# A change to a kernel

A Trainium2 kernel in Tile. Each change is traced through the code before it is run; then its result is given, and at the end why.

## The reference

~~~python
import math
import jax, jax.numpy as jnp
from jax import lax
import numpy as np
D_MODEL = 1024
BATCH = 1
SEQ = 1024
DEPTH = 1
N_MIXERS = 2
NORM_EPS = 1e-6
GLA_HEADS = 4
GLA_DK = D_MODEL // 2
GLA_DV = D_MODEL
GLA_DK_HEAD = GLA_DK // GLA_HEADS
GLA_DV_HEAD = GLA_DV // GLA_HEADS
GLA_RANK = 16
GLA_TAU = 16.0
GLA_CHUNK = 64
GLA_IN = 2 * GLA_DK + GLA_DV + GLA_RANK + GLA_DV
DSW_HEADS = 16
DSW_HEAD_DIM = D_MODEL // DSW_HEADS
DSW_WIDTH = DSW_HEADS * DSW_HEAD_DIM
DSW_GROUPS = ((128, 1), (512, 4), (2048, 16))
N_GROUPS = len(DSW_GROUPS)
DSW_IN = N_GROUPS * 3 * DSW_WIDTH + DSW_WIDTH
REL_BUCKETS = 32
REL_MAX_DIST = 2048
kernel_name = "hybrid_gla_dilated_swa_adaln"
def rmsnorm(x, g):
    x32 = x.astype(jnp.float32)
    y = x32 * lax.rsqrt(jnp.mean(x32 * x32, axis=-1, keepdims=True) + NORM_EPS)
    return y.astype(x.dtype) * g
def t5_causal_bucket(n):
    max_exact = REL_BUCKETS // 2
    nf = np.maximum(n, 1).astype(np.float32)
    large = max_exact + (np.log(nf / max_exact) / math.log(REL_MAX_DIST / max_exact)
                         * (REL_BUCKETS - max_exact)).astype(np.int32)
    large = np.minimum(large, REL_BUCKETS - 1)
    return np.where(n < max_exact, n, large).astype(np.int32)
def gla_mixer(h, w_in, w_alpha, b_alpha, norm_g, w_out):
    B, S, _ = h.shape
    H, dk, dv, C = GLA_HEADS, GLA_DK_HEAD, GLA_DV_HEAD, GLA_CHUNK
    nc = S // C
    proj = h @ w_in
    q, k, v, g_lr, r = jnp.split(
        proj, [GLA_DK, 2 * GLA_DK, 2 * GLA_DK + GLA_DV, 2 * GLA_DK + GLA_DV + GLA_RANK], axis=-1)
    log_a = jax.nn.log_sigmoid((g_lr @ w_alpha + b_alpha).astype(jnp.float32)) / GLA_TAU
    def chunks(t, d):
        return t.astype(jnp.float32).reshape(B, nc, C, H, d).transpose(0, 3, 1, 2, 4)
    q = chunks(q, dk) * (dk ** -0.5)
    k = chunks(k, dk)
    v = chunks(v, dv)
    b = jnp.cumsum(chunks(log_a, dk), axis=3)
    mid = b[:, :, :, C // 2:C // 2 + 1]
    a_intra = jnp.einsum('bhnid,bhnjd->bhnij', q * jnp.exp(b - mid), k * jnp.exp(mid - b))
    causal = jnp.tril(jnp.ones((C, C), dtype=bool))
    a_intra = jnp.where(causal, a_intra, 0.0)
    o = jnp.einsum('bhnij,bhnje->bhnie', a_intra, v)
    b_last = b[:, :, :, -1:]
    kv = jnp.einsum('bhnjd,bhnje->bhnde', k * jnp.exp(b_last - b), v)
    decay = jnp.exp(b_last[:, :, :, 0])
    def step(state, inp):
        dec, kv_n = inp
        return dec[..., None] * state + kv_n, state
    _, states = lax.scan(step, jnp.zeros((B, H, dk, dv), jnp.float32),
                         (decay.transpose(2, 0, 1, 3), kv.transpose(2, 0, 1, 3, 4)))
    o = o + jnp.einsum('bhnid,nbhde->bhnie', q * jnp.exp(b), states)
    o = o.transpose(0, 2, 3, 1, 4).reshape(B, S, H, dv)
    o = rmsnorm(o, norm_g)
    o = o.reshape(B, S, GLA_DV).astype(h.dtype) * jax.nn.silu(r)
    return o @ w_out
def dilated_group_attn(q, k, v, rel_bias, window, dil):
    B, S, H, Dh = q.shape
    span = window // dil
    L = S // dil
    nb = -(-L // span)
    Lp = nb * span
    def to_sub(t):
        t = t.reshape(B, L, dil, H, Dh).transpose(0, 2, 3, 1, 4)
        return jnp.pad(t, ((0, 0), (0, 0), (0, 0), (0, Lp - L), (0, 0)))
    def banded(t):
        tp = jnp.pad(to_sub(t), ((0, 0), (0, 0), (0, 0), (span, 0), (0, 0)))
        prev = tp[:, :, :, :Lp].reshape(B, dil, H, nb, span, Dh)
        cur = tp[:, :, :, span:].reshape(B, dil, H, nb, span, Dh)
        return jnp.concatenate([prev, cur], axis=-2)
    qs = to_sub(q).reshape(B, dil, H, nb, span, Dh)
    kb, vb = banded(k), banded(v)
    qi = np.arange(span)[:, None]
    kj = np.arange(2 * span)[None, :]
    steps = qi + span - kj
    in_window = (steps >= 0) & (steps <= span)
    bucket = t5_causal_bucket(np.clip(steps, 0, span) * dil)
    bias = rel_bias[bucket].transpose(2, 0, 1).astype(jnp.float32)
    first_block = (np.arange(nb) == 0)[:, None, None]
    mask = in_window[None] & (~first_block | (kj >= span)[None])
    logits = jnp.einsum('bdhnqe,bdhnke->bdhnqk', qs, kb).astype(jnp.float32) * (Dh ** -0.5)
    logits = jnp.where(mask, logits + bias[:, None], -jnp.inf)
    lse = jax.nn.logsumexp(logits, axis=-1)
    p = jnp.exp(logits - lse[..., None])
    o = jnp.einsum('bdhnqk,bdhnke->bdhnqe', p.astype(vb.dtype), vb)
    o = o.reshape(B, dil, H, Lp, Dh)[:, :, :, :L].transpose(0, 3, 1, 2, 4).reshape(B, S, H, Dh)
    lse = lse.reshape(B, dil, H, Lp)[:, :, :, :L].transpose(0, 3, 1, 2).reshape(B, S, H)
    return o, lse
def dilated_mixer(h, w_in, w_out, rel_bias):
    B, S, _ = h.shape
    proj = h @ w_in
    qkv = proj[..., :N_GROUPS * 3 * DSW_WIDTH].reshape(B, S, N_GROUPS, 3, DSW_HEADS, DSW_HEAD_DIM)
    gate = proj[..., N_GROUPS * 3 * DSW_WIDTH:]
    outs, lses = [], []
    for g, (window, dil) in enumerate(DSW_GROUPS):
        o, lse = dilated_group_attn(qkv[:, :, g, 0], qkv[:, :, g, 1], qkv[:, :, g, 2],
                                    rel_bias, window, dil)
        outs.append(o)
        lses.append(lse)
    w = jax.nn.softmax(jnp.stack(lses, axis=0), axis=0)
    o = jnp.sum(w[..., None] * jnp.stack(outs, axis=0).astype(jnp.float32), axis=0)
    o = o.reshape(B, S, DSW_WIDTH).astype(h.dtype) * jax.nn.silu(gate)
    return o @ w_out
def setup_inputs(seed: int = 0) -> dict:
    key = jax.random.key(seed)
    ks = jax.random.split(key, 16)
    n_gla = (DEPTH + N_MIXERS - 1) // N_MIXERS
    n_dsw = DEPTH // N_MIXERS
    nrm = jax.random.normal
    f32 = jnp.float32
    return {
        "x": nrm(ks[0], (BATCH, SEQ, D_MODEL), f32),
        "c": nrm(ks[1], (BATCH, D_MODEL), f32),
        "ada_w": nrm(ks[2], (DEPTH, D_MODEL, 3 * D_MODEL), f32) * D_MODEL ** -0.5,
        "ada_b": nrm(ks[3], (DEPTH, 3 * D_MODEL), f32) * 0.02,
        "norm_g": 1.0 + 0.05 * nrm(ks[4], (DEPTH, D_MODEL), f32),
        "gla_w_in": nrm(ks[5], (n_gla, D_MODEL, GLA_IN), f32) * D_MODEL ** -0.5,
        "gla_w_alpha": nrm(ks[6], (n_gla, GLA_RANK, GLA_DK), f32) * GLA_RANK ** -0.5,
        "gla_b_alpha": nrm(ks[7], (n_gla, GLA_DK), f32) * 0.1,
        "gla_norm_g": 1.0 + 0.05 * nrm(ks[8], (n_gla, GLA_DV_HEAD), f32),
        "gla_w_out": nrm(ks[9], (n_gla, GLA_DV, D_MODEL), f32) * GLA_DV ** -0.5,
        "dsw_w_in": nrm(ks[10], (n_dsw, D_MODEL, DSW_IN), f32) * D_MODEL ** -0.5,
        "dsw_w_out": nrm(ks[11], (n_dsw, DSW_WIDTH, D_MODEL), f32) * DSW_WIDTH ** -0.5,
        "rel_bias": nrm(ks[12], (REL_BUCKETS, DSW_HEADS), f32) * 0.5,
        "final_g": 1.0 + 0.05 * nrm(ks[13], (D_MODEL,), f32),
    }
def reference(x, c, ada_w, ada_b, norm_g, gla_w_in, gla_w_alpha, gla_b_alpha, gla_norm_g,
              gla_w_out, dsw_w_in, dsw_w_out, rel_bias, final_g):
    c_act = jax.nn.silu(c)
    for i in range(DEPTH):
        mod = c_act @ ada_w[i] + ada_b[i]
        shift, scale, gate = jnp.split(mod, 3, axis=-1)
        h = rmsnorm(x, norm_g[i]) * (1.0 + scale[:, None]) + shift[:, None]
        j = i // N_MIXERS
        if i % N_MIXERS == 0:
            y = gla_mixer(h, gla_w_in[j], gla_w_alpha[j], gla_b_alpha[j], gla_norm_g[j], gla_w_out[j])
        else:
            y = dilated_mixer(h, dsw_w_in[j], dsw_w_out[j], rel_bias)
        x = x + gate[:, None] * y
    return rmsnorm(x, final_g)
_drawn_inputs = setup_inputs
def setup_inputs(seed=0):
    import zlib
    import numpy as np
    out = dict(_drawn_inputs(seed))
    spreads = {}
    factors = {}
    for name, (base, spread) in spreads.items():
        noise = np.random.default_rng([zlib.crc32(name.encode()), seed]).standard_normal(out[name].shape)
        drawn = base * np.exp(spread * noise) if base else spread * noise
        out[name] = __import__('jax').numpy.asarray(drawn.astype(out[name].dtype))
    for name, factor in factors.items():
        out[name] = (out[name] * factor).astype(out[name].dtype)
    return out
~~~

## The kernel

This version passes the check below. Parts that the changes do not touch are left out, as marked.

~~~python
import math
import concourse.bass as bass
import concourse.tile as tile
from concourse import mybir
from concourse._compat import with_exitstack
F32 = mybir.dt.float32
F32R = mybir.dt.float32r
U8 = mybir.dt.uint8
AF = mybir.ActivationFunctionType
ALU = mybir.AluOpType
D = 1024
NT = 8
NH = 4
EPS = 1e-6
QS = 128 ** -0.5
LAG = 4
WARM = 8
TICK = 3.4133
SILU = "silu_and_others"
LNEXP = "natural_log_exp_and_others"
class Program:
    LAT = {"pe": 0.19, "act": 0.15, "dve": 0.13, "pool": 0.12, "sync": 0.95, "dma": 0.95}
    P = {"off": 8.0, "pad": 3.0}
    def __init__(self, nc):
        self.eng = {"pe": nc.tensor, "act": nc.scalar, "dve": nc.vector, "pool": nc.gpsimd, "sync": nc.sync}
        self.ops, self.acc, self.prev, self.last, self.dead = [], {}, {}, {}, set()
        self.pe_time = 0.0
        self.first_loads = True
    def engine(self, name):
        return _Engine(self, name)
    def tile(self, pool, tag, shape, dt, name):
        t = pool.tile(shape, dt, name=name, tag=tag)
        k = t.tensor.name
        self.prev[k] = self.last.get((id(pool), tag))
        self.last[id(pool), tag] = k
        self.acc[k] = []
        return t
    def region(self, ap):
        k = ap.tensor.name
        if k not in self.acc:
            return None
        (ps, n), free = ap.ap[0], ap.ap[1:]
        cols = 1
        for st, m in reversed(free):
            if st:
                cols = (1 << m) - 1 if (st, cols) == (1, 1) else sum(cols << (st * i) for i in range(m))
        return k, ap.offset // ps, ap.offset // ps + n, cols << (ap.offset % ps)
    def cost(self, e, m, out, ins, kw):
        n = 1
        for d in out.shape[1:]:
            n *= d
        psum = any(a.space == bass.MemoryType.PSUM for a in ins + [out])
        if m == "dma_start":
            return n * out.shape[0] * 4 / 360e3
        if e == "pe":
            if m == "transpose":
                return 0.11
            k = 1 if ins[0].dtype == F32R else 4
            return 0.003 + n * k / 2400 if n > 1 else 0.214
        if e == "act":
            return (0.05 if psum else 0.09) + n / 1200 + (0.1 if "accum_out" in kw else 0) + \
                (0.095 * sum(hasattr(kw.get(a, 0), "tensor") for a in ("scale", "bias")))
        if e == "dve":
            fast = m in ("tensor_copy", "tensor_scalar", "memset") and not psum
            return (0.13 if "scalar" in m else 0.068) + n * (0.52 if fast else 1.042) / 1000
        if m != "tensor_tensor":
            return 0.08 + n * 0.8 / 1000
        return 0.46 if kw.get("op") == ALU.pow else 0.11 + n * 2.1 / 1000
    def add(self, e, m, args, kw):
        aps = [a for a in list(args) + list(kw.values()) if hasattr(a, "tensor")]
        i = len(self.ops)
        out, ins = aps[0], aps[1:]
        op = dict(i=i, e=e, m=m, call=(args, kw), cost=self.cost(e, m, out, ins, kw), pred={}, pos=self.pe_time, rank=None)
        if m == "dma_start" and self.first_loads:
            op["rank"] = i - 1e6
        wr = [out] + ([kw["accum_out"]] if "accum_out" in kw else [])
        rd = [a for a in ins if not any(a is w for w in wr)]
        for w, group in ((True, wr), (False, rd)):
            for ap in group:
                r = self.region(ap)
                if r is None:
                    continue
                k = r[0]
                for j, jw, q in self.acc[k]:
                    if j == i:
                        continue
                    bank = ap.space == bass.MemoryType.PSUM and self.ops[j]["e"] != e
                    hit = (w or jw) and q[1] < r[2] and r[1] < q[2] and q[3] & r[3]
                    if bank or hit:
                        op["pred"][j] = True
                assert k not in self.dead, (k, m)
                if self.prev[k]:
                    self.dead.add(self.prev[k])
                    for j, _, _ in self.acc[self.prev[k]]:
                        op["pred"][j] = True
                self.acc[k].append((i, w, r))
        if e == "pe":
            self.pe_time += op["cost"]
        self.ops.append(op)
    def schedule(self):
# ... lines 101 to 105 left out
        def lat(a, b):
            if a["m"] == "dma_start":
                return self.LAT["dma"]
            return 0.0 if a["e"] == "pe" and b["e"] == "pe" else self.LAT[a["e"]]
        for o in reversed(ops):
            lst = o["pos"] if o["e"] == "pe" else o["pos"] + self.P["off"]
            for j in succ[o["i"]]:
                lst = min(lst, ops[j]["lst"] - lat(o, ops[j]) - o["cost"])
            o["lst"], o["key"] = lst, lst if o["rank"] is None else o["rank"]
        left = [len(o["pred"]) for o in ops]
        ready = [0.0] * len(ops)
        avail = {e: [] for e in self.eng}
        free = {e: 0.7 for e in self.eng}
        free["pe"] = -9.0
        dma_free = ring = 0.0
        done = [0.0] * 8
        cols, table = {}, SILU
        for o in ops:
            if not left[o["i"]]:
                avail[o["e"]].append(o["i"])
        order = []
        ranked = [o["i"] for o in ops if o["rank"] is not None and o["e"] == "sync"]
        ranked = [-1] + ranked[::-1]
        while True:
            best = None
            for e, a in avail.items():
                a = [i for i in a if e != "sync" or ops[i]["rank"] is None or i == ranked[-1]]
                if a:
                    t = max(free[e], min(ready[i] for i in a))
                    if best is None or t < best[0]:
                        best = (t, e, a)
            if best is None:
                break
            t, e, a = best
# ... lines 140 to 144 left out
            if o["m"] == "dma_start":
                t = max(t, done[-8])
                ring = max(ring, t) + 0.475
                free[e] = ring if e == "sync" else t + 0.06
                dma_free = end = max(dma_free, ring + 0.65) + o["cost"]
                done.append(end + self.LAT["dma"])
            else:
                c = o["cost"]
                if e == "pe":
                    tick = int(t / TICK)
                    cols[tick] = cols.get(tick, 0) + c * 2400
                    if cols.get(tick - 1, 0) < 3072:
                        c *= 2
                if e == "act":
                    f = o["call"][0][2]
                    want = SILU if f == AF.Silu else LNEXP if f in (AF.Exp, AF.Ln) else table
                    o["load"] = want if want != table else None
                    c += 1.28 if want != table else 0
                    table = want
                free[e] = end = t + c
            o["t"] = t
            order.append(o)
            for j in succ[i]:
                ready[j] = max(ready[j], end + lat(o, ops[j]))
                left[j] -= 1
                if not left[j]:
                    avail[ops[j]["e"]].append(j)
        assert len(order) == len(ops)
        return order
    def issue(self):
        for o in self.schedule():
            if o.get("load"):
                self.eng["act"].preload_act_table_set(o["load"])
            getattr(self.eng[o["e"]], o["m"])(*o["call"][0], **o["call"][1])
class _Engine:
    def __init__(self, prog, name):
        self.prog, self.name = prog, name
    def __getattr__(self, m):
        return lambda *args, **kw: self.prog.add(self.name, m, args, kw)
@with_exitstack
def gla_block(ctx, tc, x, c, ada_w, ada_b, norm_g, w_in, w_alpha, b_alpha, gn_g, w_out, final_g, out):
# ... lines 186 to 188 left out
    sb = ctx.enter_context(tc.tile_pool(name="sb", bufs=1))
    ps = ctx.enter_context(tc.tile_pool(name="ps", bufs=1, space=bass.MemoryType.PSUM))
    ctx.enter_context(tc.manual_schedule())
    cnt = [0]
    def T(tag, shape, dt=F32):
        cnt[0] += 1
        return prog.tile(sb, tag, shape, dt, f"{tag}_{cnt[0]}")
    def P(tag, shape=(128, 512)):
        cnt[0] += 1
        return prog.tile(ps, "p" + tag, list(shape), F32, f"p{tag}_{cnt[0]}")
    def f(ap):
        return ap.bitcast(F32)
    x, ada_w, ada_b, w_in, w_out = x[0], ada_w[0], ada_b[0], w_in[0], w_out[0]
    xt = x.rearrange("(t p) d -> t p d", p=128)
    ot = out[0].rearrange("(t p) d -> t p d", p=128)
    ada4 = ada_w.rearrange("(k p) (s c) -> p k s c", p=128, s=3)
    wink = w_in.rearrange("(k p) c -> k p c", p=128)
    winp = w_in.rearrange("(k p) c -> p k c", p=128)
    woutk = w_out.rearrange("(k p) c -> k p c", p=128)
    nc.scalar.preload_act_table_set(SILU)
    rows = T("rows", [32, 128])
    sync.dma_start(rows[0:8, :], c[0].rearrange("(a b) -> a b", b=128))
    act.dma_start(rows[8:16, :], norm_g[0].rearrange("(a b) -> a b", b=128))
    act.dma_start(rows[16:32, :], ada_b[0:2048].rearrange("(a b) -> a b", b=128))
    XS, ADA, WRAW = {}, {}, {}
    def load_x(t):
        XS[t] = T(f"x{t % 4}", [128, D])
        sync.dma_start(XS[t], xt[t])
    def load_ada(kt, j):
        a = T(f"qk{j + 2 * (kt % 2)}1", [128, 4, 2, 128])
        ADA[kt, j] = a
        for s in range(2):
            sync.dma_start(a[:, :, s, :], ada4[:, 4 * j:4 * j + 4, s, kt * 128:(kt + 1) * 128])
    def load_w(kt):
        for i in range(2):
            WRAW[kt, i] = T(f"raw{2 * (kt % 2) + i}", [128, 512])
            sync.dma_start(WRAW[kt, i], wink[kt, :, 512 * i:512 * i + 512])
    load_ada(0, 0)
    load_x(0)
    load_x(1)
    load_ada(0, 1)
    load_w(0)
    load_x(2)
    load_x(3)
    ident = T("ident", [128, 128])
    pool.memset(ident, 1.0)
    pool.affine_select(ident, ident, pattern=[[1, 128]], base=0, channel_multiplier=-1,
                       compare_op=ALU.is_equal, fill=0.0)
    ones = T("ones", [128, 128])
    dve.memset(ones, 1.0)
    mh = T("mh", [128, 4])
    dve.memset(mh, -0.5)
    cols = T("cols", [128, 32])
    cact = T("cact", [128, 8])
    bsc1 = T("bsc1", [128, 8])
    scol = T("scol", [128, 8])
# ... lines 245 to 247 left out
    def small_cols():
        ptr = P("tr")
        pe.transpose(ptr[:, 0:32], rows, ident[:32, :32])
        dve.tensor_copy(cols, ptr[:, 0:32])
        act.activation(cact, cols[:, 0:8], AF.Silu)
        dve.tensor_scalar(bsc1, cols[:, 24:32], 1.0, None, op0=ALU.add)
    rows2 = T("D3", [6, 128])
    cols2 = T("cols2", [128, 6])
    gcol = cols2[:, 0:2]
    bcol = cols2[:, 2:6]
    def small_cols2():
        ptr = P("md")
        pe.transpose(ptr[:, 0:6], rows2, ident[:6, :6])
        dve.tensor_copy(cols2, ptr[:, 0:6])
    def rms_sq(t):
        jk = T("hl7" if t < 4 else "G", [128, D])
        act.activation(jk, XS[t], AF.Square, accum_out=ss[:, t:t + 1])
    def rms_sc(t):
        u = ss[:, t:t + 1]
        dve.tensor_scalar(u, u, 1.0 / D, EPS, op0=ALU.mult, op1=ALU.add)
        pool.tensor_tensor(rst[:, t:t + 1], u, mh[:, 0:1], op=ALU.pow)
        r = rst[:, t:t + 1]
        if t in (2, 3):
            dve.tensor_scalar(XS[t][:, 0:128], XS[t][:, 0:128], r, None, op0=ALU.mult)
            act.activation(XS[t][:, 128:D], XS[t][:, 128:D], AF.Copy, scale=r)
        else:
            dve.tensor_scalar(XS[t], XS[t], r, None, op0=ALU.mult)
    ACC = {}
    KPE = {0: 4}
    def mod_acc(kt, j):
        if j == 0:
            ACC[kt] = [T(n, [128, 256]) for n in (("Sf0", "rs"), ("Sf1", "v4"))[kt % 2]]
        k0 = KPE.get(kt, 0)
        for kk in range(max(k0, 4 * j), 4 * j + 4):
            a = ADA[kt, j][:, kk % 4].rearrange("p s c -> p (s c)")
            acc = ACC[kt][kk % 2]
            if kk < k0 + 2:
                dve.tensor_scalar(acc, a, cact[:, kk:kk + 1], None, op0=ALU.mult)
            else:
                dve.scalar_tensor_tensor(acc, a, cact[:, kk:kk + 1], acc, op0=ALU.mult, op1=ALU.add)
        if j == 1 and not k0:
            dve.tensor_tensor(ACC[kt][0], ACC[kt][0], ACC[kt][1], op=ALU.add)
    def mod_mm(kt):
        pm = P("md")
        acc, k0 = ACC[kt], KPE.get(kt, 0)
        for kk in range(k0):
            for s in range(2):
                pe.matmul(pm[:, s:s + 1], ADA[kt, 0][:, kk, s, :], cact[:, kk:kk + 1],
                          start=kk == s == 0, stop=False)
        for i in range(2 if k0 else 1):
            for s in range(2):
                pe.matmul(pm[:, s:s + 1], acc[i][:, 128 * s:128 * s + 128], ones[:, 0:1],
                          start=k0 == i == s == 0, stop=s == 1 and (i == 1 or not k0))
        dve.tensor_tensor(tcol[:, kt:kt + 1], pm[:, 0:1], cols[:, 16 + kt:17 + kt], op=ALU.add)
        dve.scalar_tensor_tensor(scol[:, kt:kt + 1], pm[:, 1:2], bsc1[:, kt:kt + 1],
                                 cols[:, 8 + kt:9 + kt], op0=ALU.add, op1=ALU.mult)
    HH, HL = {}, {}
    HP = {}
    def h_tr(kt, half, bank, part=(0, 4)):
        p = HP[kt, half, part[0]] = P(bank)
        for i in range(*part):
            pe.transpose(p[:, i * 128:(i + 1) * 128], XS[4 * half + i][:, kt * 128:(kt + 1) * 128], ident)
    def h_hi(kt, half, part=(0, 4)):
        if half == part[0] == 0:
            HH[kt] = T(f"hh{kt}", [128, D], F32R)
            HL[kt] = T(f"hl{kt}", [128, D], F32R)
        sc, sh = scol[:, kt:kt + 1], tcol[:, kt:kt + 1]
        c0, c1 = 128 * part[0], 128 * part[1]
        p = HP[kt, half, part[0]][:, c0:c1]
        t = HP[kt, half, part[0], "t"] = T(f"Shl{(kt + part[0] // 2) % 2}", [128, 512])[:, c0:c1]
        act.activation(HH[kt][:, 512 * half + c0:512 * half + c1], p, AF.Identity, scale=sc, bias=sh)
        act.activation(t, p, AF.Identity, scale=sc, bias=sh)
    def h_lo(kt, half, part=(0, 4)):
        hs = slice(512 * half + 128 * part[0], 512 * half + 128 * part[1])
        dve.tensor_tensor(HL[kt][:, hs], HP[kt, half, part[0], "t"], f(HH[kt][:, hs]), op=ALU.subtract)
    def h_tile(kt, half, bank):
        h_tr(kt, half, bank)
        h_hi(kt, half)
        h_lo(kt, half)
    WH, WL = {}, {}
    def w_split(kt):
        WH[kt] = T(f"wa{2 * kt}", [128, D], F32R)
        WL[kt] = T(f"wa{2 * kt + 1}", [128, D], F32R)
        for i in range(2):
            cs = slice(512 * i, 512 * i + 512)
            act.activation(WH[kt][:, cs], WRAW[kt, i], AF.Copy)
            pool.tensor_tensor(WL[kt][:, cs], WRAW[kt, i], f(WH[kt][:, cs]), op=ALU.subtract)
    PAIRS = ((0, 0), (0, 1), (1, 0))
    def proj_pass(p, kt, half, m, j):
        hs = slice(512 * half, 512 * half + 512)
        w = (WH, WL, WH)[j][kt]
        h = (HH, HH, HL)[j][kt]
        pe.matmul(p, w[:, m * 128:(m + 1) * 128], h[:, hs],
                  start=(kt == 0 and j == 0), stop=(kt == 7 and j == 2))
    QK = {}
    def evac_qk(p, m, half, eng):
        h, isk = m % 4, m // 4
        if (h, half) not in QK:
            QK[h, half] = T(f"qk{h}{half}", [128, 2, 512])
        dst = QK[h, half][:, isk, :]
        if eng == "a":
            act.activation(dst, p, AF.Copy, scale=1.0 if isk else QS)
        elif isk:
            dve.tensor_copy(dst, p)
        else:
            dve.tensor_scalar(dst, p, QS, None, op0=ALU.mult)
    WG = T("wg", [128, 8, 128], F32R)
    WA = T("WA", [128, 512], F32R)
    gw = T("ATf0", [128, 8, 16])
    zz = T("ATf1", [128, 128])
    war = T("qk30", [128, 512])
    def gate_w_load():
        sync.dma_start(rows2[0:2, :], gn_g[0].rearrange("(a b) -> a b", b=128))
        sync.dma_start(rows2[2:6, :], b_alpha[0].rearrange("(a b) -> a b", b=128))
        pool.memset(zz, 0.0)
        pool.memset(war, 0.0)
        sync.dma_start(gw, winp[:, :, 2048:2064])
        for q0 in (0, 32, 64, 96):
            sync.dma_start(war[q0:q0 + 16, :], w_alpha[0])
    def gate_w_conv():
        dve.tensor_copy(WG, zz.rearrange("p (o m) -> p o m", o=1).to_broadcast([128, 8, 128]))
        act.activation(WA, war, AF.Copy)
        for q0 in (0, 32, 96):
            act.activation(WG[:, :, q0:q0 + 16], gw, AF.Copy)
        dve.tensor_tensor(WG[:, :, 64:80], gw, f(WG[:, :, 0:16]), op=ALU.subtract)
        dve.tensor_tensor(WA[32:64, :], war[32:64, :], f(WA[32:64, :]), op=ALU.subtract)
    LO, HI = (0, 2), (2, 4)
    for t in range(4):
        rms_sq(t)
        if t == 0:
# ... lines 378 to 387 left out
    h_lo(0, 0, HI)
    load_ada(1, 0)
    load_ada(1, 1)
    load_w(1)
    w_split(0)
# ... lines 393 to 399 left out
    for kt in range(8):
        prog.pe_time += prog.P["pad"]
        if kt < 6:
            load_ada(kt + 2, 0)
            load_ada(kt + 2, 1)
            load_w(kt + 2)
        if kt == 0:
            for half in range(2):
                hs = slice(256 * half, 256 * half + 256)
                for j in range(3):
                    for m in M6:
                        pe.matmul(mp[m][:, hs], (WH, WL, WH)[j][0][:, m * 128:(m + 1) * 128],
                                  (HH, HH, HL)[j][0][:, hs], start=half == j == 0, stop=False)
                prog.pe_time += 2.0
        for j in range(3):
            for m in M6:
                if kt > 0:
                    proj_pass(mp[m], kt, 0, m, j)
            if kt < 7 and j == 0:
                mod_mm(kt + 1)
                h_tr(kt + 1, 0, "tr")
                w_split(kt + 1)
                h_hi(kt + 1, 0)
                h_lo(kt + 1, 0)
                if kt < 6:
                    mod_acc(kt + 2, 0)
                    mod_acc(kt + 2, 1)
    gate_w_load()
    small_cols2()
    gate_w_conv()
    for t in range(4, 8):
        load_x(t)
    prog.first_loads = False
    for i, m in enumerate(M6):
        evac_qk(mp[m], m, 0, "ad"[i % 2])
    for t in range(4, 8):
        rms_sq(t)
        rms_sc(t)
    G = T("G", [128, D], F32R)
    def g_mm(half, bank):
        p = P(bank)
        hs = slice(512 * half, 512 * half + 512)
        for kt in range(8):
            pe.matmul(p, WG[:, kt, :], HH[kt][:, hs], start=kt == 0, stop=False)
            pe.matmul(p, WG[:, kt, :], HL[kt][:, hs], start=False, stop=kt == 7)
        act.activation(G[:, hs], p, AF.Copy)
        dve.tensor_tensor(G[96:128, hs], p[96:128, :], f(G[96:128, hs]), op=ALU.subtract)
    for i, m in enumerate((3, 7)):
        p = P(f"m{i}")
        for kt in range(8):
            for j in range(3):
                proj_pass(p, kt, 0, m, j)
            if 8 * i + kt >= 5 and kt % 2 == 1:
                k1 = (8 * i + kt - 5) // 2
                h_tile(k1, 1, ("tr", "m4")[k1 % 2])
# ... lines 455 to 458 left out
    RING = ["x0", "x1", "x2", "x3", "wa0", "wa1", "wa2", "wa3"]
    WP, WPR = {}, {}
    def load_piece(b, kt, slot=None):
        if slot is None:
            r = T(f"raw{kt % 4}", [128, 512])
# ... lines 464 to 473 left out
    def scale_piece(b, kt):
        r = WPR[b, kt]
        dve.scalar_tensor_tensor(r, r, gcol[:, kt % 2:kt % 2 + 1],
                                 GB[:, 512 * (b - 4):512 * (b - 4) + 512], op0=ALU.mult, op1=ALU.mult)
    def conv_piece(b, kt):
        w = T(RING[kt], [128, 2, 512], F32R)
        WP[b, kt] = w
        r = WPR[b, kt]
        act.activation(w[:, 0, :], r, AF.Copy)
        eng = pool if kt in (2, 4, 6) else dve
        eng.tensor_tensor(w[:, 1, :], r, f(w[:, 0, :]), op=ALU.subtract)
    p3, p7 = P("m2"), P("m3")
    for kt in range(8):
# ... lines 487 to 491 left out
    for kt in range(4):
        load_piece(0, kt)
    for kt in range(4):
# ... lines 495 to 498 left out
    for kt in range(8):
# ... lines 500 to 502 left out
        if kt in (1, 2):
# ... lines 504 to 517 left out
    ATF = [T(f"ATf{i}", [128, 128]) for i in range(2)]
    for i in range(2):
        pool.memset(ATF[i], 0.0)
    ET = T("wa14", [128, 4, 256])
    KT = T("wa15", [128, 2, 2, 256], F32R)
    XF = T("wa7", [128, D])
    XH = [T(f"wa{8 + i}", [128, D], F32R) for i in range(2)]
    XL = [T(f"wa{10 + i}", [128, D], F32R) for i in range(2)]
    VT = [T(f"wa{4 + i}", [128, 2, 2, 256], F32R) for i in range(2)]
    VT = [VT[i // 2][:, i % 2] for i in range(4)] + [T("v4", [128, 2, 256], F32R)]
    SF = [T(f"Sf{i}", [128, 256]) for i in range(2)]
# ... lines 529 to 531 left out
    OG, X, SHL, KD = {}, {}, {}, {}
    def c4(ap):
        return ap.rearrange("p (c i) -> p c i", i=64)
    def e_head(u):
        h, half, o = u // 4, (u % 4) // 2, 256 * (u % 2)
        pz = P("tr")
        ts = slice(256 * (u % 4), 256 * (u % 4) + 256)
        pe.matmul(pz[:, :256], WA[:, 128 * h:128 * h + 128], G[:, ts], start=True, stop=True)
        t1, t2 = ET[:, 0, :], ET[:, 1, :]
        dve.tensor_scalar(t2, pz[:, :256], bcol[:, h:h + 1], 0.0, op0=ALU.add, op1=ALU.min)
        act.activation(t1, pz[:, :256], AF.Abs, bias=bcol[:, h:h + 1])
        act.activation(t1, t1, AF.Exp, scale=-1.0)
        act.activation(t1, t1, AF.Ln, bias=1.0)
    def e_scan(u):
# ... lines 546 to 551 left out
        Q = Xf[:, 0:384].rearrange("p (s i) -> p s i", s=2)
# ... lines 553 to 559 left out
    def e_exp(u):
        B, D1 = ET[:, 2, :], ET[:, 3, :]
        Xf, kd = XF, KD[u]
        Q = Xf[:, 0:384].rearrange("p (s i) -> p s i", s=2)
        q4 = Xf[:, 0:384].rearrange("p (s a i) -> p s a i", s=2, a=3)
        B2 = B.rearrange("p (s i) -> p s i", s=2)
        act.activation(Xf[:, 640:896], B, AF.Exp, scale=1 / 16)
        act.activation(q4[:, :, 0:3:2, :], D1.rearrange("p (s a i) -> p s a i", s=2, a=2), AF.Exp, scale=1 / 16)
        act.activation(Q[:, :, 64:128], Q[:, :, 64:128], AF.Exp, scale=1 / 16)
        act.activation(Xf[:, 384:640], D1, AF.Exp, scale=-1 / 16)
        act.activation(kd, kd, AF.Exp, scale=1 / 16)
        act.activation(dec[:, 2 * u:2 * u + 2], B2[:, :, 127], AF.Exp, scale=1 / 16)
    def e_mul(u):
        h, half, o = u // 4, (u % 4) // 2, 256 * (u % 2)
        q = QK[h, half][:, 0, o:o + 256]
        k = QK[h, half][:, 1, o:o + 256]
        Xf, kd = XF, KD[u]
        Q = Xf[:, 0:384].rearrange("p (s i) -> p s i", s=2)
        q2 = q.rearrange("p (s i) -> p s i", s=2)
        dve.tensor_tensor(kd, kd, k, op=ALU.mult)
        dve.tensor_tensor(Xf[:, 640:896], Xf[:, 640:896], q, op=ALU.mult)
        dve.tensor_tensor(Q[:, :, 0:128], Q[:, :, 0:128], q2, op=ALU.mult)
        dve.tensor_tensor(Q[:, :, 128:192], Q[:, :, 128:192], q2[:, :, 64:128], op=ALU.mult)
        dve.tensor_tensor(Xf[:, 384:640], Xf[:, 384:640], k, op=ALU.mult)
    def e_split(u):
        xh, xl = XH[u % 2][:, 0:896], XL[u % 2][:, 0:896]
        act.activation(xh, XF[:, 0:896], AF.Copy)
        pool.tensor_tensor(xl, XF[:, 0:896], f(xh), op=ALU.subtract)
        X[u] = (xh, xl)
    def e_kt(u):
        p = P("md")
        for s in range(2):
            pe.transpose(p[:, 128 * s:128 * s + 128], KD[u][:, 128 * s:128 * s + 128], ident)
        kt = KT[:, u % 2]
        act.activation(kt[:, 0, :], p[:, :256], AF.Copy)
        dve.tensor_tensor(kt[:, 1, :], p[:, :256], f(kt[:, 0, :]), op=ALU.subtract)
    def mm3(p, a, b, first=True, last=True):
        for j, (i0, i1) in enumerate(PAIRS):
            pe.matmul(p, a[i0], b[i1], start=first and j == 0, stop=last and j == 2)
    ATH, PO = {}, {}
    def gla_at(n):
        u, s = n // 2, n % 2
        p = P("m0")
        mm3(p[:, 0:192], [a[:, 384 + 128 * s:512 + 128 * s] for a in X[u]],
            [a[:, 192 * s:192 * s + 192] for a in X[u]])
        at = ATF[n % 2]
        dve.copy_predicated(at[0:64, :], mask[0:64, :], p[0:64, 0:128])
        dve.copy_predicated(at[64:128, 64:128], mask[64:128, 64:128], p[64:128, 128:192])
        ah, al = XH[n % 2][:, 896:1024], XL[n % 2][:, 896:1024]
        ATH[n] = (ah, al)
        dve.tensor_copy(ah, at)
        dve.tensor_tensor(al, at, f(ah), op=ALU.subtract)
    def vt(n):
        v = VT[n % 5]
        return [v[:, 0, :], v[:, 1, :]]
    def gla_kv(n):
        if n % 8 == 7:
            return
        u, s = n // 2, n % 2
        p = P("m1")
        kt = KT[:, u % 2]
# ... lines 621 to 624 left out
        else:
            dve.scalar_tensor_tensor(sf, so, dec[:, n:n + 1], p[:, :256], op0=ALU.mult, op1=ALU.add)
        sh = T(f"Shl{n % 2}", [128, 2, 256], F32R)
        SHL[n + 1] = sh
        act.activation(sh[:, 0, :], sf, AF.Copy)
        pool.tensor_tensor(sh[:, 1, :], sf, f(sh[:, 0, :]), op=ALU.subtract)
    def gla_o(n):
        u, s = n // 2, n % 2
        p = P(("m4", "m5")[n % 2])
        PO[n] = p
        inter = n % 8 != 0
        if inter:
            mm3(p[:, :256], [X[u][i][:, 640 + 128 * s:768 + 128 * s] for i in range(2)],
                [SHL[n][:, i, :] for i in range(2)], last=False)
        mm3(p[:, :256], ATH[n], vt(n), first=not inter)
        act.activation(p[:, 256:512], p[:, :256], AF.Square, accum_out=oss[:, n:n + 1])
        dve.tensor_scalar(oss[:, n:n + 1], oss[:, n:n + 1], 1.0 / 256, EPS, op0=ALU.mult, op1=ALU.add)
        pool.tensor_tensor(ors[:, n:n + 1], oss[:, n:n + 1], mh[:, 0:1], op=ALU.pow)
    def gla_og(n):
        og = OG[n // 4][:, n % 4, :]
        dve.scalar_tensor_tensor(og, PO[n][:, :256], ors[:, n:n + 1], og, op0=ALU.mult, op1=ALU.mult)
    def og_tag(b):
        return f"wa{12 + b}" if b < 2 else f"qk{b // 2 - 1}{b % 2}"
    VB = ["m2", "m3"]
    def vr_evac(n, p):
        if n % 4 == 0:
            OG[n // 4] = T(og_tag(n // 4), [128, 4, 256])
        v = VT[n % 5]
        act.activation(v[:, 0, :], p[:, 0:256], AF.Copy)
        dve.tensor_tensor(v[:, 1, :], p[:, 0:256], f(v[:, 0, :]), op=ALU.subtract)
        act.activation(OG[n // 4][:, n % 4, :], p[:, 256:512], AF.Copy)
    def silu(b):
        o = OG[b].rearrange("p a e -> p (a e)")
        act.activation(o, o, AF.Silu)
    GB = T("wg", [128, D])
    GA = {}
    def gate_init():
        pool.memset(GB, 0.0)
        sync.dma_start(GB[0:1, :], ada_b[2048:3072].rearrange("(o d) -> o d", o=1))
    def gate_load(i):
        GA[i] = T(f"raw{i % 4}", [128, 512])
        kk, j = i // 2, i % 2
        sync.dma_start(GA[i], ada_w[kk * 128:(kk + 1) * 128, 2048 + 512 * j:2560 + 512 * j])
    def gate_acc(i):
        kk, j = i // 2, i % 2
        g = GB[:, 512 * j:512 * j + 512]
        dve.scalar_tensor_tensor(g, GA[i], cact[:, kk:kk + 1], g, op0=ALU.mult, op1=ALU.add)
    def gate_bc(i):
        p = P("tr")
        pe.matmul(p, ones, GB[:, 512 * i:512 * i + 512], start=True, stop=True)
        dve.tensor_copy(GB[:, 512 * i:512 * i + 512], p)
    OT = {}
    def o_tr(t):
# ... lines 678 to 680 left out
        for g in range(2):
            p = P(("tr", "md")[g])
            for i in range(4):
                e = 4 * g + i
                src = OG[(e // 2) * 2 + t // 4][:, t % 4, 128 * (e % 2):128 * (e % 2) + 128]
                pe.transpose(p[:, 128 * i:128 * i + 128], src, ident)
            hi = oh[:, 4 * g:4 * g + 4, :].rearrange("p a b -> p (a b)")
            lo = ol[:, 4 * g:4 * g + 4, :].rearrange("p a b -> p (a b)")
            act.activation(hi, p, AF.Copy)
            dve.tensor_tensor(lo, p, f(hi), op=ALU.subtract)
    XRT = ["qk30", "G", "qk31", "wa7", "wa4", "wa5", "wa14", "wa8"]
    XR, FS = {}, {}
    def load_xr(t):
        XR[t] = T(XRT[t], [128, D])
        sync.dma_start(XR[t], xt[t])
    def hooks(s):
        H = {}
        def at(k, fn, *a):
            H.setdefault(k, []).append((fn, a))
        n = s - LAG
        u = (s - 2) // 2
        b, t = s // 8, s % 8
        if t == 0 and 1 <= b < 6:
            for k in (6, 7):
                at(k - 6, conv_piece, b, k)
        if s % 4 == 1 and 5 <= s <= 33:
            at(4 if s < 33 else 0, silu, s // 4 - 1)
        if 0 <= u < 16:
            if s % 2 == 0:
                at(0, e_head, u)
                at(3, e_scan, u)
                at(4, e_exp, u)
                at(6, e_mul, u)
            else:
                at(0, e_split, u)
                at(3, e_kt, u)
        if 0 <= n < 32:
            at(1, gla_at, n)
            at(2, gla_kv, n)
            at(5, gla_o, n)
        if 0 <= n - 1 < 32:
            at(7, gla_og, n - 1)
        if b < 5:
            x45, x67 = (f"qk{b}0", "wa6") if b < 4 else ("wa10", "wa11")
            if t == (2 if b >= 3 else 5):
                for k in range(4):
                    at(5, load_piece, b + 1, k)
            if (b, t) == (4, 4) or b < 4 and t == (2 if b == 3 else 5):
                for k in (6, 7):
                    at(5 if b < 4 else 0, load_piece, b + 1, k, x67)
            if t == 6:
                for k in (4, 5):
                    at(0, load_piece, b + 1, k, x45)
            if t == 7:
                for k in range(6):
# ... lines 736 to 761 left out
    def run_hooks(H, k):
        for fn, a in H.get(k, ()):
            fn(*a)
    for s in range(32):
        H = hooks(s)
        t = s % 8
        p = P(VB[s % 2])
        for kt in range(8):
# ... lines 770 to 777 left out
    for s in range(32, 48):
        H = hooks(s)
# ... lines 780 to 782 left out
        fss = FS[t]
        def finish(p, c0, c1, i):
            dve.tensor_tensor(xr[:, c0:c1], p, xr[:, c0:c1], op=ALU.add)
            act.activation(p, xr[:, c0:c1], AF.Square, accum_out=fss[:, i:i + 1])
        parts = [(0, 512)] if s < 47 else [(0, 256), (256, 512)]
        for i, (c0, c1) in enumerate(parts):
# ... lines 789 to 800 left out
            else:
                dve.tensor_tensor(fss[:, 0:1], fss[:, 0:1], fss[:, a + i:a + i + 1], op=ALU.add)
                if s == 47:
                    cs = slice(0 if i == 0 else 512 + c0, 512 + c1)
                    dve.tensor_tensor(xr[:, cs], xr[:, cs], fg[:, cs], op=ALU.mult)
        if s == 36:
            fg = T("wa9", [128, D])
            sync.dma_start(fg, bass.AP(tensor=final_g.tensor, offset=final_g.offset, ap=[[0, 128], [1, D]]))
            dve.tensor_scalar(fg, fg, D ** 0.5, None, op0=ALU.mult)
        if a == 1:
            r = fss[:, 3:4]
            pool.tensor_tensor(r, fss[:, 0:1], mh[:, 0:1], op=ALU.pow)
            if s < 47:
                dve.scalar_tensor_tensor(xr, xr, r, fg, op0=ALU.mult, op1=ALU.mult)
                sync.dma_start(ot[t], xr)
            else:
                dve.tensor_scalar(xr[:, 0:640], xr[:, 0:640], r, None, op0=ALU.mult)
                sync.dma_start(ot[t][:, 0:640], xr[:, 0:640])
                act.activation(xr[:, 640:D], xr[:, 640:D], AF.Copy, scale=r)
                sync.dma_start(ot[t][:, 640:D], xr[:, 640:D])
    prog.issue()
_INS = ["x", "c", "ada_w", "ada_b", "norm_g", "gla_w_in", "gla_w_alpha", "gla_b_alpha", "gla_norm_g",
        "gla_w_out", "final_g"]
def kernel(**inputs):
    import numpy as np
    import concourse.bacc as bacc
    from concourse.bass_utils import run_bass_kernel_spmd as run
    nc = bacc.Bacc("TRN2", target_bir_lowering=False, num_devices=1)
    arrays, args = {}, []
    for n in _INS:
        a = np.ascontiguousarray(inputs[n])
        arrays["in_" + n] = a
        args.append(nc.dram_tensor("in_" + n, a.shape, mybir.dt.from_np(a.dtype), kind="ExternalInput").ap())
    o = nc.dram_tensor("out_0", (1, 1024, 1024), F32, kind="ExternalOutput").ap()
    with tile.TileContext(nc) as tc:
        gla_block(tc, *args, o)
    r = run(nc, [arrays], core_ids=[0])
    return r.results[0]["out_0"]
~~~

## The check

Each version is built for the chip and then run in the instruction-level simulator with its race detector on. The run must end, and the outputs must be finite and agree with the reference within bounds. A version can fail by a data race, a semaphore race, a deadlock, NaN or inf, wrong values, a read of memory that it has not written, or a refusal by the build. The simulator fills memory that was never written with NaN and refuses most reads of bytes that still belong to an earlier tile. Tile gives a tile its slot at its first write; tiles of one tag take their slots in the order in which the code first writes them, while other ready work may be reordered; a deadlock over slots is found when the kernel is built.

## Change 1, to the kernel above

~~~diff
--- before.py
+++ after.py
@@ -56,7 +56,7 @@
             if m == "transpose":
                 return 0.11
             k = 1 if ins[0].dtype == F32R else 4
-            return 0.003 + n * k / 2400 if n > 1 else 0.214
+            return 0.0135 + n * k / 2400 if n > 1 else 0.214
         if e == "act":
             return (0.05 if psum else 0.09) + n / 1200 + (0.1 if "accum_out" in kw else 0) + \
                 (0.095 * sum(hasattr(kw.get(a, 0), "tensor") for a in ("scale", "bias")))
@@ -71,6 +71,9 @@
         i = len(self.ops)
         out, ins = aps[0], aps[1:]
         op = dict(i=i, e=e, m=m, call=(args, kw), cost=self.cost(e, m, out, ins, kw), pred={}, pos=self.pe_time, rank=None)
+        big = [a for a in ins if a.space != bass.MemoryType.PSUM and len(a.shape) > 1 and a.shape[-1] > 1]
+        fast = m in ("tensor_copy", "tensor_scalar") and out.space != bass.MemoryType.PSUM
+        op["lock"] = bool(e == "pool" and big or e == "dve" and (len(big) > 1 or big and fast))
         if m == "dma_start" and self.first_loads:
             op["rank"] = i - 1e6
         wr = [out] + ([kw["accum_out"]] if "accum_out" in kw else [])
@@ -118,6 +121,7 @@
         free = {e: 0.7 for e in self.eng}
         free["pe"] = -9.0
         dma_free = ring = 0.0
+        port = {"dve": 0.0, "pool": 0.0}
         done = [0.0] * 8
         cols, table = {}, SILU
         for o in ops:
@@ -161,6 +165,9 @@
                     o["load"] = want if want != table else None
                     c += 1.28 if want != table else 0
                     table = want
+                if o["lock"]:
+                    t = max(t, port["pool" if e == "dve" else "dve"])
+                    port[e] = t + c
                 free[e] = end = t + c
             o["t"] = t
             order.append(o)
@@ -212,7 +219,7 @@
     act.dma_start(rows[16:32, :], ada_b[0:2048].rearrange("(a b) -> a b", b=128))
     XS, ADA, WRAW = {}, {}, {}
     def load_x(t):
-        XS[t] = T(f"x{t % 4}", [128, D])
+        XS[t] = T(f"x{t}" if t < 4 else f"qk{t - 4}0", [128, D])
         sync.dma_start(XS[t], xt[t])
     def load_ada(kt, j):
         a = T(f"qk{j + 2 * (kt % 2)}1", [128, 4, 2, 128])
@@ -220,13 +227,15 @@
         for s in range(2):
             sync.dma_start(a[:, :, s, :], ada4[:, 4 * j:4 * j + 4, s, kt * 128:(kt + 1) * 128])
     def load_w(kt):
-        for i in range(2):
-            WRAW[kt, i] = T(f"raw{2 * (kt % 2) + i}", [128, 512])
-            sync.dma_start(WRAW[kt, i], wink[kt, :, 512 * i:512 * i + 512])
+        WRAW[kt] = T(f"raw{kt % 2}", [128, 2, 384])
+        sync.dma_start(WRAW[kt], wink[kt, :, 0:1024].rearrange("p (i c) -> p i c", i=2)[:, :, 0:384])
+    def load_w3(kt):
+        WRAW[kt, 3] = T(f"raw{2 + kt % 2}", [128, 2, 128])
+        sync.dma_start(WRAW[kt, 3], wink[kt, :, 0:1024].rearrange("p (i c) -> p i c", i=2)[:, :, 384:512])
     load_ada(0, 0)
+    load_ada(0, 1)
     load_x(0)
     load_x(1)
-    load_ada(0, 1)
     load_w(0)
     load_x(2)
     load_x(3)
@@ -273,31 +282,33 @@
         else:
             dve.tensor_scalar(XS[t], XS[t], r, None, op0=ALU.mult)
     ACC = {}
-    KPE = {0: 4}
+    KPE = {0: 8}
     def mod_acc(kt, j):
+        k0 = KPE.get(kt, 0)
+        if k0 == 8:
+            return
         if j == 0:
             ACC[kt] = [T(n, [128, 256]) for n in (("Sf0", "rs"), ("Sf1", "v4"))[kt % 2]]
-        k0 = KPE.get(kt, 0)
         for kk in range(max(k0, 4 * j), 4 * j + 4):
             a = ADA[kt, j][:, kk % 4].rearrange("p s c -> p (s c)")
             acc = ACC[kt][kk % 2]
             if kk < k0 + 2:
-                dve.tensor_scalar(acc, a, cact[:, kk:kk + 1], None, op0=ALU.mult)
+                act.activation(acc, a, AF.Copy, scale=cact[:, kk:kk + 1])
             else:
                 dve.scalar_tensor_tensor(acc, a, cact[:, kk:kk + 1], acc, op0=ALU.mult, op1=ALU.add)
         if j == 1 and not k0:
             dve.tensor_tensor(ACC[kt][0], ACC[kt][0], ACC[kt][1], op=ALU.add)
     def mod_mm(kt):
         pm = P("md")
-        acc, k0 = ACC[kt], KPE.get(kt, 0)
+        k0 = KPE.get(kt, 0)
         for kk in range(k0):
             for s in range(2):
-                pe.matmul(pm[:, s:s + 1], ADA[kt, 0][:, kk, s, :], cact[:, kk:kk + 1],
-                          start=kk == s == 0, stop=False)
-        for i in range(2 if k0 else 1):
+                pe.matmul(pm[:, s:s + 1], ADA[kt, kk // 4][:, kk % 4, s, :], cact[:, kk:kk + 1],
+                          start=kk == s == 0, stop=kk == 7 and s == 1)
+        if not k0:
             for s in range(2):
-                pe.matmul(pm[:, s:s + 1], acc[i][:, 128 * s:128 * s + 128], ones[:, 0:1],
-                          start=k0 == i == s == 0, stop=s == 1 and (i == 1 or not k0))
+                pe.matmul(pm[:, s:s + 1], ACC[kt][0][:, 128 * s:128 * s + 128], ones[:, 0:1],
+                          start=s == 0, stop=s == 1)
         dve.tensor_tensor(tcol[:, kt:kt + 1], pm[:, 0:1], cols[:, 16 + kt:17 + kt], op=ALU.add)
         dve.scalar_tensor_tensor(scol[:, kt:kt + 1], pm[:, 1:2], bsc1[:, kt:kt + 1],
                                  cols[:, 8 + kt:9 + kt], op0=ALU.add, op1=ALU.mult)
@@ -325,13 +336,14 @@
         h_hi(kt, half)
         h_lo(kt, half)
     WH, WL = {}, {}
-    def w_split(kt):
-        WH[kt] = T(f"wa{2 * kt}", [128, D], F32R)
-        WL[kt] = T(f"wa{2 * kt + 1}", [128, D], F32R)
-        for i in range(2):
-            cs = slice(512 * i, 512 * i + 512)
-            act.activation(WH[kt][:, cs], WRAW[kt, i], AF.Copy)
-            pool.tensor_tensor(WL[kt][:, cs], WRAW[kt, i], f(WH[kt][:, cs]), op=ALU.subtract)
+    def w_split(kt, c0=0, c1=384):
+        if c0 == 0:
+            WH[kt] = T(f"wa{2 * kt}", [128, D], F32R)
+            WL[kt] = T(f"wa{2 * kt + 1}", [128, D], F32R)
+        raw = WRAW[kt] if c0 == 0 else WRAW[kt, 3]
+        hi, lo = (w[kt].rearrange("p (i c) -> p i c", i=2)[:, :, c0:c1] for w in (WH, WL))
+        act.activation(hi, raw, AF.Copy)
+        dve.tensor_tensor(lo, raw, f(hi), op=ALU.subtract)
     PAIRS = ((0, 0), (0, 1), (1, 0))
     def proj_pass(p, kt, half, m, j):
         hs = slice(512 * half, 512 * half + 512)
@@ -343,7 +355,7 @@
     def evac_qk(p, m, half, eng):
         h, isk = m % 4, m // 4
         if (h, half) not in QK:
-            QK[h, half] = T(f"qk{h}{half}", [128, 2, 512])
+            QK[h, half] = T(f"qk{h}{1 - half}", [128, 2, 512])
         dst = QK[h, half][:, isk, :]
         if eng == "a":
             act.activation(dst, p, AF.Copy, scale=1.0 if isk else QS)
@@ -355,8 +367,9 @@
     WA = T("WA", [128, 512], F32R)
     gw = T("ATf0", [128, 8, 16])
     zz = T("ATf1", [128, 128])
-    war = T("qk30", [128, 512])
+    W = {}
     def gate_w_load():
+        war = W["a"] = T("x1", [128, 512])
         sync.dma_start(rows2[0:2, :], gn_g[0].rearrange("(a b) -> a b", b=128))
         sync.dma_start(rows2[2:6, :], b_alpha[0].rearrange("(a b) -> a b", b=128))
         pool.memset(zz, 0.0)
@@ -365,6 +378,7 @@
         for q0 in (0, 32, 64, 96):
             sync.dma_start(war[q0:q0 + 16, :], w_alpha[0])
     def gate_w_conv():
+        war = W["a"]
         dve.tensor_copy(WG, zz.rearrange("p (o m) -> p o m", o=1).to_broadcast([128, 8, 128]))
         act.activation(WA, war, AF.Copy)
         for q0 in (0, 32, 96):
@@ -424,11 +438,14 @@
                 if kt < 6:
                     mod_acc(kt + 2, 0)
                     mod_acc(kt + 2, 1)
+    for t in range(4, 8):
+        load_x(t)
+    for kt in range(8):
+        load_w3(kt)
+        w_split(kt, 384, 512)
     gate_w_load()
     small_cols2()
     gate_w_conv()
-    for t in range(4, 8):
-        load_x(t)
     prog.first_loads = False
     for i, m in enumerate(M6):
         evac_qk(mp[m], m, 0, "ad"[i % 2])
@@ -644,7 +661,7 @@
         og = OG[n // 4][:, n % 4, :]
         dve.scalar_tensor_tensor(og, PO[n][:, :256], ors[:, n:n + 1], og, op0=ALU.mult, op1=ALU.mult)
     def og_tag(b):
-        return f"wa{12 + b}" if b < 2 else f"qk{b // 2 - 1}{b % 2}"
+        return f"wa{12 + b}" if b < 2 else f"qk{b // 2 - 1}{1 - b % 2}"
     VB = ["m2", "m3"]
     def vr_evac(n, p):
         if n % 4 == 0:
@@ -688,7 +705,7 @@
             lo = ol[:, 4 * g:4 * g + 4, :].rearrange("p a b -> p (a b)")
             act.activation(hi, p, AF.Copy)
             dve.tensor_tensor(lo, p, f(hi), op=ALU.subtract)
-    XRT = ["qk30", "G", "qk31", "wa7", "wa4", "wa5", "wa14", "wa8"]
+    XRT = ["qk31", "G", "qk30", "wa7", "wa4", "wa5", "wa14", "wa8"]
     XR, FS = {}, {}
     def load_xr(t):
         XR[t] = T(XRT[t], [128, D])
@@ -714,14 +731,14 @@
             else:
                 at(0, e_split, u)
                 at(3, e_kt, u)
+        if 0 <= n - 1 < 32:
+            at(0, gla_o, n - 1)
+            at(6, gla_og, n - 1)
         if 0 <= n < 32:
-            at(1, gla_at, n)
-            at(2, gla_kv, n)
-            at(5, gla_o, n)
-        if 0 <= n - 1 < 32:
-            at(7, gla_og, n - 1)
+            at(2, gla_at, n)
+            at(5, gla_kv, n)
         if b < 5:
-            x45, x67 = (f"qk{b}0", "wa6") if b < 4 else ("wa10", "wa11")
+            x45, x67 = (f"qk{b}1", "wa6") if b < 4 else ("wa10", "wa11")
             if t == (2 if b >= 3 else 5):
                 for k in range(4):
                     at(5, load_piece, b + 1, k)
@@ -825,7 +842,7 @@
     import numpy as np
     import concourse.bacc as bacc
     from concourse.bass_utils import run_bass_kernel_spmd as run
-    nc = bacc.Bacc("TRN2", target_bir_lowering=False, num_devices=1)
+    nc = bacc.Bacc("TRN2", target_bir_lowering=False, num_devices=1, dynamic_dma_scratch_size=4096)
     arrays, args = {}, []
     for n in _INS:
         a = np.ascontiguousarray(inputs[n])
~~~

### Trace

1. Hunks in order.
 - `cost`: PE constant 0.003 becomes 0.0135.
 - `add`: new field `op["lock"]`.
 - `schedule`: new dict `port`; `t` may be pushed later.
 - `load_x`: tiles 4 to 7 move from `x0..x3` to `qk00, qk10, qk20, qk30`.
 - `load_w`: one `[128,2,384]` tile in `raw0/raw1`. New `load_w3`: `[128,2,128]` in `raw2/raw3`. `load_ada(0,1)` is issued earlier.
 - `KPE = {0: 8}`, `mod_acc`, `mod_mm`: kt 0 entirely on PE; first products on ACT.
 - `w_split`: column range; low part on DVE instead of Pool.
 - `evac_qk`, `og_tag`, `XRT`, `x45`: last index of the `qk` tags flipped.
 - `war`: tag `qk30` becomes `x1`.
 - After the kt loop: `load_x(4..7)`, then eight `load_w3`/`w_split(kt, 384, 512)`.
 - Hooks: `gla_o(n-1)` at 0, `gla_og(n-1)` at 6, `gla_at(n)` at 2, `gla_kv(n)` at 5.
 - `Bacc(..., dynamic_dma_scratch_size=4096)`.

2. Scheduler edits. Every op gets `lock`; `o["lock"]` is read in the non-DMA branch only. `a.space` was already read for all of `ins` in `cost`, and `a.shape` exists on tiles and access patterns. Can new times break an order? An op enters `avail` only when `left[j]` reaches 0, so any costs give an order that respects `pred`. Ranked sync loads go in code order, and code order satisfies every `pred`, because preds always have smaller `i`. No cycle arises from this hunk.

3. `load_w`. `wink[kt,:,0:1024]` viewed `p i c` with c = 512, cut to 0:384, gives columns 0..383 and 512..895. `w_split` views `WH[kt]` the same way, so shapes are [128,2,384] on all three operands. `load_w3` brings 384..511 and 896..1023. With m blocks of 128 columns, these are exactly m = 3 and m = 7. Is any 3 or 7 block read before `w_split(kt, 384, 512)`? `M6` is on an unprinted line. However `for i, m in enumerate((3, 7))` computes those two for half 0 later, with start and stop of their own, and `evac_qk(mp[m], m, 0, ...)` covers the rest. Those matmuls follow the new loop in the text, so their reads of `WH[kt]` find the writes.

4. Slots of `raw`. Trip kt=0 loads `WRAW[2]` into `raw0`; `w_split(0)` is earlier in the text. Trip kt=1 loads `WRAW[3]` into `raw1`; `w_split(1)` ran in trip 0. Trip 5 loads `WRAW[7]`; `w_split(5)` ran in trip 4. `load_w3(2)` takes `raw2` after `w_split(0,384,512)`, and `load_w3(7)` takes `raw3` after kt=5's split. `raw` is later reused by `load_piece` and `gate_load`, after the last split. No dead tile is accessed.

5. Operand legality of the split. The low part is `dve.tensor_tensor(lo, raw, f(hi))`: both inputs in SBUF from partition 0, an F32R output as in `h_lo`, and a strided bitcast as in `f(WG[:, :, 0:16])`. The Trainium skill asks VectorE's two SBUF inputs to start in the same quadrant (its VectorE page), and they do.

6. `mod_mm(0)`. It reads `ADA[0, kk // 4][:, kk % 4, s, :]` for kk 0..7; both tiles are loaded. Start is set only at kk=0, s=0. The second column's first matmul finds its bits cleared and overwrites; later ones add. The Trainium skill's PSUM page gives that rule: `first_mm` clears bits for the whole bank. Is 16 columns' worth of open accumulation shared badly? Only columns 0 and 1 of one bank, with one start. Right. For kt ≥ 1 the formula reduces to the old one, start at s=0 and stop at s=1. `ACC[0]` is not set now, and `mod_mm` touches `ACC` only under `if not k0`. `load_ada(2, j)` reuses `qk01/qk11` after these PE reads, since `mod_mm(0)` must precede `h_hi(0, ...)`, which reads `scol`.

7. `mod_acc`. `act.activation(acc, a, AF.Copy, scale=cact[:, kk:kk+1])` has a `[128,1]` pointer scale, the form already used in `rms_sc`. kk 0 and 1 write `acc` before kk 2 and 3 read it.

8. The `qk` flip. Loads of x 4..7 fill `qk{h}0` first; ADA occupies `qk{h}1`. `QK[h,0]` now takes `qk{h}1` after the ADA loop. `QK[h,1]` takes `qk{h}0`: are x4..x7 finished? A half-1 result needs `HH[7]` for half 1, and so all `h_tr(kt, 1, ...)` transposes, before its evacuation. So the readers come first. With `war` out of `qk30`, x7 has that slot to itself.

9. Later users. `og_tag`: b=2 is `qk01`, 3 is `qk00`, 6 is `qk21`, 7 is `qk20`. Old half-0 slots map to new half-0 slots. `x45 = qk{b}1` holds the half-0 data of head b: for b=0 loaded at s=6, and `e_mul(1)` read `QK[0,0]` at s=4; for b=3 loaded at s=30, and `e_mul(13)` ran at s=28. `XRT` swaps the two head-3 tags alike. Unprinted lines of `load_piece`, `hooks` and `o_tr` may name tags; nothing printed shows a literal left behind.

10. `war` in `x1`. XS[1] is read by `rms_sc(1)` and `h_tr(kt, 0, ...)`, last at kt=6 for block 7, before `gate_w_load`. `pool.memset(war, 0.0)` writes all partitions before the four DMAs; `gate_w_conv` reads `W["a"]`. The next tenant is `RING[1]`, in `conv_piece`, later.

11. Hooks: `gla_o(n)` moves from step n+4, k=5 to step n+5, k=0. What does it read that may be overwritten?
 - `SHL[n]` sits in `Shl{(n-1)%2}`; its next allocation is `gla_kv(n+1)` at step n+5, k=5. The read at k=0 is earlier. First trip: n=1 reads at s=6 k0, and `gla_kv(2)` writes at s=6 k5. Near the end, n=29 reads at s=34 k0, `gla_kv(30)` writes at s=34 k5.
 - `VT[n%5]` is overwritten by `vr_evac(n+5)`, belonging to step n+5. Could that evacuation come before k=0? Its `p` needs all eight kt products of step n+5, so it follows the hook loop, whose k=0 comes early. The call lines are not printed; were it deferred one step, it would be `VT[(s-1)%5]` that is written, another slot.
 - `X[u]`, n=2u+1: read at s=2u+6 k0; `e_split(u+2)` at s=2u+7.
 - `ATH[n]`: rewritten by `gla_at(n+2)` at s=n+6 k2.

12. Other hook moves. `gla_kv(n)` at k5 reads KT of u; `e_kt(u+2)` comes at s=2u+7 k3, after s=2u+5 k5. `PO[n]` now lives from k0 to k6 of one step, inside its former span s k5 to s+1 k7, so no other bank user can newly intrude. Silu is at k4 (k0 at s=33), `gla_og(s-5)` at k6: silu still precedes the gate product. `gla_og` only moved earlier, so `o_tr` still follows it. k=6 is a visited index, since `e_mul(15)` at s=32 relies on it.

13. Space. `raw0/raw1` grow 1024 bytes each, 2048 in all; `raw2/raw3` stay at 2048 through `load_piece` and `gate_load`. The scratch request drops to 4096 from the 16 KiB carveout the Trainium skill's SBUF page describes, which gives more than it takes. No printed DMA is issued from Pool, so the small descriptor ring is not in use. Whether the builder takes the argument is not shown.

14. Weighing. Nothing found fails. The riskiest access is `gla_o(n)` reading `SHL[n]` and `VT[n%5]` one step later; `at(0, gla_o, n - 1)` against `at(5, gla_kv, n)` closes the first, and the completeness of `p` before `vr_evac` closes the second. What remains is unprinted tag literals and the scratch argument. A pass is forecast.

Verdict before the run: it passes the check (chance of passing: 86 in 100).

### Result

The version passed the check. It also gave the right result on a Trainium2 chip.

## Why change 1 passed

A near version gave wrong values:

~~~text
output 0 (1, 1024, 1024): relative error 1.963e-01 (under 2e-2 is asked for); farthest at (0, 81, 587): 0.9644758105278015 for -2.80643892288208
~~~

From that version to this one (the hunks that bear on the fault; 16 others are left out):

~~~diff
--- before.py
+++ after.py
@@ -717,10 +734,10 @@
         if 0 <= n - 1 < 32:
             at(0, gla_o, n - 1)
-            at(3, gla_og, n - 1)
+            at(6, gla_og, n - 1)
         if 0 <= n < 32:
             at(2, gla_at, n)
             at(5, gla_kv, n)
         if b < 5:
-            x45, x67 = (f"qk{b}0", "wa6") if b < 4 else ("wa10", "wa11")
+            x45, x67 = (f"qk{b}1", "wa6") if b < 4 else ("wa10", "wa11")
             if t == (2 if b >= 3 else 5):
                 for k in range(4):
~~~

The change moves `gla_og` earlier, and the place it could break is its order with `silu`, which rewrites the same OG slice in place. `silu(b)` is hooked at index 4 when `s = 4b + 5` and s is below 33. In that same step `gla_og(n - 1)` has n - 1 = 4b, the first chunk of OG[b]. With `at(6, gla_og, n - 1)`, silu of r comes first and the norm product second.

The near version had `at(3, gla_og, n - 1)`. It therefore recorded the product before silu and computed silu of (o · rs · r) instead of o · rs · silu(r). `Program.add` builds dependencies from recording order, so it kept that wrong order faithfully: finite values, no race.

By count the near version hits n = 0, 4, …, 24. Chunk 28 escapes, because at s = 33 silu sits at index 0. These are tokens 0–127 for all heads and 512–639 for heads 0 to 2. The message's farthest point, token 81, lies in the first range; it names no instruction pair, but the printed lines give the wrong order directly. The kernel before the change was protected by `at(7, gla_og, n - 1)`. The deciding rule comes from the code: silu must be applied to the gate before the product overwrites it.

The trace in hindsight. The forecast was right. Step 12 decided it: "Silu is at k4 (k0 at s=33), gla_og(s-5) at k6: silu still precedes the gate product". That is the very order the near version broke.

Recounted: `SHL[n]` read at step n+5 index 0 against `gla_kv(n+1)` at step n+5 index 5; raw growth 2 × 1024 bytes.

Step 14 ranked the `SHL` and `VT` reads as riskiest instead; the near version had the same `gla_o` and `gla_kv` indices, so its run does not point there. Step 11 on `vr_evac` and step 3 on `M6` rested on left-out lines. The pass settles, for these runs, the scratch argument the builder had to take and the unprinted tag names.

To carry over. When a hook that updates a buffer in place moves to another index, compare it with every other in-place update of that buffer in the same step; a tracker that follows recording order keeps a wrong order without any race.
